# Block-diagonal, column-tiled matmuls for the three coarsest masked levels of the HGRN2 intra-chunk product

A Trainium2 kernel in raw Bass, reviewed for correctness before it was run.

## The reference

~~~python
import math
import jax, jax.numpy as jnp
from jax import lax
import numpy as np
D_MODEL = 2048
BATCH = 1
SEQ = 512
DEPTH = 2
PLE_DIM = 256
HEAD_DIM = 128
NSA_HEADS = D_MODEL // 256
NSA_KV_GROUPS = 2
NSA_HPG = NSA_HEADS // NSA_KV_GROUPS
NSA_WIDTH = NSA_HEADS * HEAD_DIM
KV_W = NSA_KV_GROUPS * HEAD_DIM
CMP_LEN = 32
CMP_STRIDE = 16
SEL_BLOCK = 64
SEL_TOPK = 16
WINDOW = 512
Q_BLOCK = 128
HG_HEADS = D_MODEL // 256
HG_DK = 128
HG_DV = 128
HG_WIDTH = HG_HEADS * HG_DV
HG_CHUNK = 64
CONV_CH = D_MODEL
CONV_K = 31
N_EVEN = (DEPTH + 1) // 2
N_ODD = DEPTH // 2
DEEPNORM_ALPHA = (2.0 * DEPTH) ** 0.25
DEEPNORM_BETA = (8.0 * DEPTH) ** -0.25
LN_EPS = 1e-5
EVEN_SPLITS = (NSA_WIDTH, KV_W, KV_W, KV_W, KV_W, KV_W, KV_W, NSA_HEADS * 3, NSA_WIDTH,
               HG_HEADS * HG_DK, HG_HEADS * HG_DK, HG_WIDTH, HG_WIDTH)
EVEN_IN = sum(EVEN_SPLITS)
kernel_name = "hybrid_nsa_hgrn2_conformer_deepnorm"
def _layernorm(x, g, b):
    xf = x.astype(jnp.float32)
    mu = jnp.mean(xf, axis=-1, keepdims=True)
    var = jnp.mean(jnp.square(xf - mu), axis=-1, keepdims=True)
    return ((xf - mu) * lax.rsqrt(var + LN_EPS) * g + b).astype(x.dtype)
def _masked_softmax(s, mask):
    s = jnp.where(mask, s.astype(jnp.float32), -1e30)
    return jnp.where(mask, jax.nn.softmax(s, axis=-1), 0.0)
def _alibi_slopes(n):
    return jnp.asarray(2.0 ** (-8.0 * np.arange(1, n + 1) / n), jnp.float32)
def _cmp_sel_overlap(n_cmp, n_sel):
    s = np.arange(n_cmp)[:, None] * CMP_STRIDE
    b = np.arange(n_sel)[None, :] * SEL_BLOCK
    ov = np.clip(np.minimum(s + CMP_LEN, b + SEL_BLOCK) - np.maximum(s, b), 0, None) / CMP_LEN
    return jnp.asarray(ov, jnp.float32)
def _nsa(q, k_cmp, v_cmp, k_slc, v_slc, k_win, v_win, gates, pe_k, w1_k, w2_k, pe_v, w1_v, w2_v):
    B, T, _ = q.shape
    G, Hg, dh = NSA_KV_GROUPS, NSA_HPG, HEAD_DIM
    q = q.reshape(B, T, G, Hg, dh) * dh ** -0.5
    def compress(raw, pe, w1, w2):
        r = raw.reshape(B, T // CMP_STRIDE, CMP_STRIDE, G, dh)
        blk = jnp.concatenate([r[:, :-1], r[:, 1:]], axis=2) + pe[:, None, :]
        blk = blk.transpose(0, 1, 3, 2, 4).reshape(B, -1, G, CMP_LEN * dh)
        return jax.nn.gelu(blk @ w1) @ w2
    kc = compress(k_cmp, pe_k, w1_k, w2_k)
    vc = compress(v_cmp, pe_v, w1_v, w2_v)
    n_cmp = T // CMP_STRIDE - 1
    cmp_end = jnp.arange(n_cmp) * CMP_STRIDE + CMP_LEN - 1
    n_sel = T // SEL_BLOCK
    topk = min(SEL_TOPK, n_sel)
    overlap = _cmp_sel_overlap(n_cmp, n_sel)
    ks = k_slc.reshape(B, n_sel, SEL_BLOCK, G, dh).transpose(0, 3, 1, 2, 4)
    vs = v_slc.reshape(B, n_sel, SEL_BLOCK, G, dh).transpose(0, 3, 1, 2, 4)
    pad = ((0, 0), (WINDOW, 0), (0, 0), (0, 0))
    kw = jnp.pad(k_win.reshape(B, T, G, dh), pad)
    vw = jnp.pad(v_win.reshape(B, T, G, dh), pad)
    gates = jax.nn.sigmoid(gates.astype(jnp.float32)).reshape(B, T, G, Hg, 3)
    slopes = _alibi_slopes(NSA_HEADS).reshape(1, G, Hg, 1, 1)
    bidx = jnp.arange(B)[:, None, None, None]
    gidx = jnp.arange(G)[None, :, None, None]
    sel_j = jnp.arange(n_sel)
    m_sel = topk * SEL_BLOCK
    def block(bi):
        t0 = bi * Q_BLOCK
        tpos = t0 + jnp.arange(Q_BLOCK)
        qb = lax.dynamic_slice_in_dim(q, t0, Q_BLOCK, axis=1)
        d_c = tpos[:, None] - cmp_end[None, :]
        s = jnp.einsum('btghd,bngd->bghtn', qb, kc) - slopes * d_c
        p_c = _masked_softmax(s, d_c >= 0)
        o_c = jnp.einsum('bghtn,bngd->btghd', p_c, vc)
        imp = jnp.einsum('bghtn,nj->bgtj', p_c, overlap)
        cur = (tpos // SEL_BLOCK)[:, None]
        forced = (sel_j == 0) | (sel_j == cur) | (sel_j == cur - 1)
        imp = jnp.where(forced, 1e9, imp)
        imp = jnp.where(sel_j * SEL_BLOCK > tpos[:, None], -1e9, imp)
        _, idx = lax.top_k(imp, topk)
        kg = ks[bidx, gidx, idx].reshape(B, G, Q_BLOCK, m_sel, dh)
        vg = vs[bidx, gidx, idx].reshape(B, G, Q_BLOCK, m_sel, dh)
        pos = (idx[..., None] * SEL_BLOCK + jnp.arange(SEL_BLOCK)).reshape(B, G, 1, Q_BLOCK, m_sel)
        d_s = tpos[:, None] - pos
        s = jnp.einsum('btghd,bgtmd->bghtm', qb, kg) - slopes * d_s
        p_s = _masked_softmax(s, d_s >= 0)
        o_s = jnp.einsum('bghtm,bgtmd->btghd', p_s, vg)
        kwb = lax.dynamic_slice_in_dim(kw, t0, Q_BLOCK + WINDOW, axis=1)
        vwb = lax.dynamic_slice_in_dim(vw, t0, Q_BLOCK + WINDOW, axis=1)
        kpos = t0 - WINDOW + jnp.arange(Q_BLOCK + WINDOW)
        d_w = tpos[:, None] - kpos[None, :]
        mask_w = (d_w >= 0) & (d_w < WINDOW) & (kpos >= 0)[None, :]
        s = jnp.einsum('btghd,bsgd->bghts', qb, kwb) - slopes * d_w
        p_w = _masked_softmax(s, mask_w)
        o_w = jnp.einsum('bghts,bsgd->btghd', p_w, vwb)
        gb = lax.dynamic_slice_in_dim(gates, t0, Q_BLOCK, axis=1)
        return gb[..., 0:1] * o_c + gb[..., 1:2] * o_s + gb[..., 2:3] * o_w
    out = lax.map(block, jnp.arange(T // Q_BLOCK))
    return out.transpose(1, 0, 2, 3, 4, 5).reshape(B, T, NSA_WIDTH)
def _hgrn2(q, k, logf, v):
    B, T, H, dk = q.shape
    dv = v.shape[-1]
    n = T // HG_CHUNK
    def to_chunks(a):
        return a.reshape(B, n, HG_CHUNK, H, a.shape[-1]).transpose(1, 0, 3, 2, 4)
    qc, kc, gc, vc = to_chunks(q), to_chunks(k), to_chunks(logf), to_chunks(v)
    gc = jnp.cumsum(gc, axis=3)
    mask = jnp.tril(jnp.ones((HG_CHUNK, HG_CHUNK), bool))[:, :, None]
    def step(S, inp):
        q_, k_, g_, v_ = inp
        o_inter = jnp.einsum('bhtk,bhkv->bhtv', q_ * jnp.exp(g_), S)
        diff = g_[:, :, :, None, :] - g_[:, :, None, :, :]
        decay = jnp.where(mask, jnp.exp(jnp.where(mask, diff, 0.0)), 0.0)
        a = jnp.einsum('bhtk,bhtsk,bhsk->bhts', q_, decay, k_)
        o = o_inter + jnp.einsum('bhts,bhsv->bhtv', a, v_)
        g_last = g_[:, :, -1, :]
        S = jnp.exp(g_last)[..., None] * S + jnp.einsum(
            'bhsk,bhsv->bhkv', k_ * jnp.exp(g_last[:, :, None, :] - g_), v_)
        return S, o
    S0 = jnp.zeros((B, H, dk, dv), jnp.float32)
    _, o = lax.scan(step, S0, (qc, kc, gc, vc))
    return o.transpose(1, 0, 3, 2, 4).reshape(B, T, H, dv)
def _even_layer(x, w_in, pe_k, w1_k, w2_k, pe_v, w1_v, w2_v, hg_norm, lb, w_out):
    B, T, _ = x.shape
    parts = jnp.split(x @ w_in, np.cumsum(EVEN_SPLITS)[:-1].tolist(), axis=-1)
    nq, kc, vc, ks, vs, kw, vw, ng, nz, hq, hf, hi, hz = parts
    a = _nsa(nq, kc, vc, ks, vs, kw, vw, ng, pe_k, w1_k, w2_k, pe_v, w1_v, w2_v)
    hq = jax.nn.silu(hq.astype(jnp.float32)).reshape(B, T, HG_HEADS, HG_DK)
    hf = hf.astype(jnp.float32).reshape(B, T, HG_HEADS, HG_DK)
    lbh = lb.reshape(HG_HEADS, HG_DK)
    f = lbh + (1.0 - lbh) * jax.nn.sigmoid(hf)
    k = (1.0 - lbh) * jax.nn.sigmoid(-hf)
    o = _hgrn2(hq, k, jnp.log(f), hi.astype(jnp.float32).reshape(B, T, HG_HEADS, HG_DV))
    o = o * lax.rsqrt(jnp.mean(jnp.square(o), axis=-1, keepdims=True) + LN_EPS)
    o = o.reshape(B, T, HG_WIDTH) * hg_norm
    y = jnp.concatenate([a * jax.nn.silu(nz), o * jax.nn.silu(hz)], axis=-1).astype(x.dtype)
    return y @ w_out
def _conv_layer(x, w_in, conv_w, conv_b, ln_g, ln_b, w_out):
    a, b, z = jnp.split(x @ w_in, 3, axis=-1)
    u = a * jax.nn.sigmoid(b)
    c = lax.conv_general_dilated(u, conv_w[:, None, :].astype(u.dtype), window_strides=(1,),
                                 padding=[(CONV_K - 1, 0)], dimension_numbers=('NWC', 'WIO', 'NWC'),
                                 feature_group_count=CONV_CH) + conv_b
    c = _layernorm(c, ln_g, ln_b)
    return (jax.nn.silu(c) * jax.nn.silu(z)) @ w_out
def setup_inputs(seed: int = 0) -> dict:
    key = jax.random.key(seed)
    ks = jax.random.split(key, 24)
    def nrm(k, shape, scale):
        return jax.random.normal(k, shape, jnp.float32) * scale
    cw = CMP_LEN * HEAD_DIM
    return {
        'x': nrm(ks[0], (BATCH, SEQ, D_MODEL), 1.0),
        'p': nrm(ks[1], (DEPTH, BATCH, SEQ, PLE_DIM), 1.0),
        'ev_w_in': nrm(ks[2], (N_EVEN, D_MODEL, EVEN_IN), D_MODEL ** -0.5),
        'ev_cmp_pe_k': nrm(ks[3], (N_EVEN, CMP_LEN, HEAD_DIM), 0.1),
        'ev_cmp_w1_k': nrm(ks[4], (N_EVEN, cw, HEAD_DIM), cw ** -0.5),
        'ev_cmp_w2_k': nrm(ks[5], (N_EVEN, HEAD_DIM, HEAD_DIM), HEAD_DIM ** -0.5),
        'ev_cmp_pe_v': nrm(ks[6], (N_EVEN, CMP_LEN, HEAD_DIM), 0.1),
        'ev_cmp_w1_v': nrm(ks[7], (N_EVEN, cw, HEAD_DIM), cw ** -0.5),
        'ev_cmp_w2_v': nrm(ks[8], (N_EVEN, HEAD_DIM, HEAD_DIM), HEAD_DIM ** -0.5),
        'ev_hg_norm': 1.0 + nrm(ks[9], (N_EVEN, HG_WIDTH), 0.1),
        'hgrn_lb': nrm(ks[10], (N_EVEN, HG_HEADS * HG_DK), 1.0),
        'ev_w_out': nrm(ks[11], (N_EVEN, NSA_WIDTH + HG_WIDTH, D_MODEL),
                        (NSA_WIDTH + HG_WIDTH) ** -0.5 * DEEPNORM_BETA),
        'od_w_in': nrm(ks[12], (N_ODD, D_MODEL, 3 * CONV_CH), D_MODEL ** -0.5),
        'od_conv_w': nrm(ks[13], (N_ODD, CONV_K, CONV_CH), CONV_K ** -0.5),
        'od_conv_b': nrm(ks[14], (N_ODD, CONV_CH), 0.02),
        'od_ln_g': 1.0 + nrm(ks[15], (N_ODD, CONV_CH), 0.1),
        'od_ln_b': nrm(ks[16], (N_ODD, CONV_CH), 0.02),
        'od_w_out': nrm(ks[17], (N_ODD, CONV_CH, D_MODEL), CONV_CH ** -0.5 * DEEPNORM_BETA),
        'post_ln_g': 1.0 + nrm(ks[18], (DEPTH, D_MODEL), 0.1),
        'post_ln_b': nrm(ks[19], (DEPTH, D_MODEL), 0.02),
        'ple_w': nrm(ks[20], (DEPTH, PLE_DIM, D_MODEL), PLE_DIM ** -0.5),
        'ple_gate_w': nrm(ks[21], (DEPTH, D_MODEL, D_MODEL), D_MODEL ** -0.5),
    }
def reference(x, p, ev_w_in, ev_cmp_pe_k, ev_cmp_w1_k, ev_cmp_w2_k, ev_cmp_pe_v, ev_cmp_w1_v,
              ev_cmp_w2_v, ev_hg_norm, hgrn_lb, ev_w_out, od_w_in, od_conv_w, od_conv_b, od_ln_g,
              od_ln_b, od_w_out, post_ln_g, post_ln_b, ple_w, ple_gate_w):
    lb_all = jnp.cumsum(jax.nn.softmax(hgrn_lb.astype(jnp.float32), axis=0), axis=0)
    lb_all = lb_all - lb_all[0:1]
    for i in range(DEPTH):
        j = i // 2
        if i % 2 == 0:
            y = _even_layer(x, ev_w_in[j], ev_cmp_pe_k[j], ev_cmp_w1_k[j], ev_cmp_w2_k[j],
                            ev_cmp_pe_v[j], ev_cmp_w1_v[j], ev_cmp_w2_v[j], ev_hg_norm[j],
                            lb_all[j], ev_w_out[j])
        else:
            y = _conv_layer(x, od_w_in[j], od_conv_w[j], od_conv_b[j], od_ln_g[j], od_ln_b[j],
                            od_w_out[j])
        x = _layernorm(DEEPNORM_ALPHA * x + y, post_ln_g[i], post_ln_b[i])
        x = x + (p[i] @ ple_w[i]) * jax.nn.sigmoid(x @ ple_gate_w[i])
    return x
_drawn_inputs = setup_inputs
def setup_inputs(seed=0):
    import zlib
    import numpy as np
    out = dict(_drawn_inputs(seed))
    spreads = {}
    factors = {'ev_cmp_pe_k': 8.0,
     'ev_cmp_w1_k': 8.0,
     'ev_cmp_w2_k': 8.0,
     'ev_cmp_pe_v': 8.0,
     'ev_hg_norm': 4.736,
     'od_conv_b': 8.0,
     'od_ln_g': 3.973,
     'od_ln_b': 24.696}
    for name, (base, spread) in spreads.items():
        noise = np.random.default_rng([zlib.crc32(name.encode()), seed]).standard_normal(out[name].shape)
        drawn = base * np.exp(spread * noise) if base else spread * noise
        out[name] = __import__('jax').numpy.asarray(drawn.astype(out[name].dtype))
    for name, factor in factors.items():
        out[name] = (out[name] * factor).astype(out[name].dtype)
    return out
~~~

## The kernel before

This version passed the check below.

Parts that the change does not touch are left out, as marked.

~~~python
import numpy as np
from contextlib import ExitStack
import concourse.bass as bass
from concourse import mybir
P = 128
T = 512
D = 2048
KC = D // P
NT = T // P
HEADS = 8
GROUPS = 2
HPG = HEADS // GROUPS
CMP_LEN, CMP_STRIDE = 32, 16
NCMP = T // CMP_STRIDE - 1
CONV_K = 31
PLE_K = 2
ALPHA = (2.0 * 2) ** 0.25
EPS = 1e-5
C_FIRST = 6
WARM_UP = 14
LAG = 6
NEG = -1e30
LN_FLOOR = 2.0 ** -63
W_KV = 0
W_HEAD = 13
W_PLE = ((61, 78), (143, 160))
W_OUT = (62, 144)
W_GATE = (79, 161)
W_CONV = 95
W_TILES = 177
G_PLE = ((61, 85), (157, 181))
G_OUT = (69, 165)
G_GATE = (93, 189)
G_CONV = 109
HALVES = (64, 32, 16, 8, 4, 2, 1)
LEVELS = 8
HALF = P // 2
MASKS = P + len(HALVES) * HALF
C_LNG = 0
C_LNB = C_LNG + 32
C_CG = C_LNB + 32
C_CB = C_CG + KC
C_CBIAS = C_CB + KC
C_CW = C_CBIAS + KC
C_NORM = C_CW + KC * CONV_K
C_LBRAW = C_NORM + HEADS
C_PE = C_LBRAW + HEADS
C_SLOPE = C_PE + 2 * CMP_LEN
C_SEEN = C_SLOPE + HEADS
C_ID = C_SEEN + 1
C_DIST = C_ID + P
C_DISTC = C_DIST + T
C_TILE = C_DISTC + NT * NCMP
NPAR = C_TILE + NT
def constants():
    t = np.arange(P)[:, None]
    slope = np.broadcast_to(2.0 ** (-8.0 * np.arange(1, HEADS + 1) / HEADS), (P, HEADS))
    seen = (t >= CMP_LEN - 1).astype(np.float32)
    x = np.arange(T)[None, :] - (T - P) - t
    dist = np.where(x <= 0, x, NEG)
    end = np.arange(NCMP) * CMP_STRIDE + CMP_LEN - 1
    tt = np.arange(NT)[None, :, None] * P + t[:, :, None]
    distc = np.where(end <= tt, end - tt, NEG).reshape(P, -1)
    tile = np.arange(P)[:, None] // 32 == np.arange(NT)[None, :]
    cols = np.concatenate([slope, seen, np.eye(P), dist, distc, tile], axis=1).astype(np.float32)
    masks = np.zeros((P, MASKS), np.float32)
    masks[:, :P] = np.eye(P)
    s, u = np.arange(P)[:, None], np.arange(P)
    for e, half in enumerate(HALVES):
        second = u[u % (2 * half) >= half]
        masks[:, P + e * HALF:P + (e + 1) * HALF] = (s // (2 * half) == second // (2 * half)) & (s % (2 * half) < half)
    return cols, masks
LN_COUNTS = dict(
    half_summed=4, shift_done=1, shift_ready=1, sums_set=3, centred=16, c_summed=16, squared=16, sq_summed=16, mean_sum=1,
    var_sum=1, ln_step=6, var=1, ln_log=1, ln_guess=1, diag_d=1, diag_r=1, mean_spread=1, dev_spread=1, less_mean=16, normed=16)
class Idx:
    def __init__(self, base, mul=0, var=0):
        self.base, self.mul, self.var = base, mul, var
    def n(self, off=0):
        return self.var * self.mul + (self.base + off) if self.mul else self.base + off
    def half(self, off=0):
        return self.var * (self.mul // 2) + (self.base // 2 + off) if self.mul else self.base // 2 + off
    def plus(self, k):
        return Idx(self.base + k, self.mul, self.var)
    @property
    def slot(self):
        return self.base % 2
def wait(eng, sem, value):
    if not isinstance(value, int) or value > 0:
        eng.wait_ge(sem, value)
def build(nc, xT, wall, w1, w2, pT, par_in, masks_in, out):
    F = mybir.dt.float32
    R = mybir.dt.float32r
    U8 = mybir.dt.uint8
    ALU = mybir.AluOpType
    ACT = mybir.ActivationFunctionType
    ds = bass.ds
    x2_dram = nc.dram_tensor("x2_residual", [P, KC * T], F).ap()
    with ExitStack() as ctx:
        def sb(name, shape, dt=F):
            return ctx.enter_context(nc.sbuf_tensor(name, shape, dt))
        sems = {}
        def S(name):
            if name not in sems:
                sems[name] = ctx.enter_context(nc.semaphore(name))
            return sems[name]
        w_raw = sb("w_raw", [P, 2, D])
        w_hi = sb("w_hi", [P, 2, D], R)
        w_lo = sb("w_lo", [P, 2, D], R)
        a_hi = sb("a_hi", [P, KC, T], R)
        a_lo = sb("a_lo", [P, KC, T], R)
        Y = sb("Y", [P, KC * T])
        Z = sb("Z", [P, KC * T])
        tmp = sb("tmp", [P, 2688])
        par = sb("par", [P, NPAR])
        msk = sb("msk", [P, MASKS], U8)
        ones = sb("ones", [P, P])
        p_hi = sb("p_hi", [P, PLE_K, T], R)
        p_lo = sb("p_lo", [P, PLE_K, T], R)
        bias = sb("bias", [P, T + NT * NCMP])
        kcT = sb("kcT", [P, GROUPS * NCMP])
        vc4 = sb("vc4", [P, GROUPS, P])
        gates = sb("gates", [P, 3 * HEADS, NT])
        mx = sb("mx", [P, 12])
        nmx = sb("nmx", [P, 12])
        rsum = sb("rsum", [P, 12])
        rg = sb("rg", [P, 12])
        eglast = sb("eglast", [P, NT])
        stat = sb("stat", [P, 5 * NT])
        lb = sb("lb", [P, 4, HEADS])
        ident = par[:, C_ID:C_ID + P]
        def pcol(c, j):
            return par[:, ds(j + c, 1)] if not isinstance(j, int) else par[:, c + j:c + j + 1]
        def chunk(buf, j):
            return buf[:, ds(j * T, T)] if not isinstance(j, int) else buf[:, j * T:(j + 1) * T]
        ksT, kwT, vs, vw = [[Z[:, (2 * n + g) * T:(2 * n + g + 1) * T] for g in range(GROUPS)] for n in range(4)]
        ZU = 8 * T
        prob = Z[:, ZU:ZU + 1280]
        qT = Z[:, ZU + 1280:ZU + 1792]
        ring = [Z[:, ZU + T * r:ZU + T * (r + 1)] for r in range(3)]
        pair = Z[:, ZU + 3 * T:ZU + 3 * T + T // 2]
        kp = Z[:, ZU:ZU + T]
        probT = Z[:, ZU + 1792:ZU + 3072]
        viT = Z[:, ZU + 1792:ZU + 1792 + T]
        kpT = Z[:, ZU + 1792 + T:ZU + 1792 + 2 * T]
        gg = Z[:, ZU + 3072:ZU + 3584]
        vi = gg
        kk = Z[:, ZU + 3584:ZU + 4096]
        blk = [Z[:, ZU + n * CMP_LEN * HALF:ZU + (n + 1) * CMP_LEN * HALF].rearrange("p (l n) -> p l n", l=CMP_LEN) for n in range(2)]
        sg = tmp[:, 0:T]
        osb = tmp[:, T:2 * T]
        qg = tmp[:, 2 * T:3 * T]
        sq_h = rst_h = qg
        qq = tmp[:, 3 * T:4 * T]
        state = tmp[:, 3 * T:3 * T + 3 * P]
        probcT = tmp[:, 4 * T:5 * T]
        AT = tmp[:, 4 * T:5 * T]
        probc = tmp[:, 5 * T:5 * T + P]
        probc31 = probc.rearrange("p (t n) -> p t n", t=NT)[:, :, 0:NCMP]
        nz_s = Y[:, 7 * T:8 * T]
        hz_s = Y[:, 15 * T:16 * T]
        p_raw0 = vT2 = tmp[:, 0:2 * T]
        gT = tmp[0:3 * HEADS, 2 * T:3 * T]
        gel_k = tmp[:, 3 * T:3 * T + GROUPS * NCMP]
        gel_v = tmp[:, 3 * T + 64:3 * T + 64 + GROUPS * P]
        w2_sb = tmp[:, 3 * T + 320:3 * T + 320 + 2 * P]
        hidden = [tmp[:, 4 * T + 64 + n * P:4 * T + 64 + (n + 1) * P] for n in range(2)]
        w1_sb = [Y[:, 4096 * n:4096 * (n + 1)] for n in range(2)]
        ln_sq = [tmp[:, 0:T], tmp[:, T:2 * T]]
        ln_shift = diag_d = tmp[:, 2 * T:3 * T]
        ln_sqs = tmp[:, 3 * T:4 * T]
        UW = T + CONV_K - 1
        ln_sum = diag_r = tmp[:, 2 * UW + 2 * T:2 * UW + 3 * T]
        U = [tmp[:, n * UW:(n + 1) * UW] for n in range(2)]
        conv_sg = tmp[:, 2 * UW:2 * UW + T]
        c_shift = c_diag_d = tmp[:, 2 * UW + T:2 * UW + 2 * T]
        c_sq = [Z[:, 12 * T:13 * T], Z[:, 13 * T:14 * T]]
        c_sqs = Z[:, 14 * T:15 * T]
        p_raw1 = Z[:, 14 * T:16 * T]
        POFF = (0, 128, 384, 768)
        TOFF = (0, 512, 1024, 896)
        def prob_of(ti):
            return prob[:, POFF[ti]:POFF[ti] + (ti + 1) * P]
        def pb(name):
            return ctx.enter_context(nc.psum_tensor(name, [P, T], F))
        G = [pb("G0"), pb("G1")]
        X = [pb("X0"), pb("X1"), pb("X2")]
        TB = [pb("T0"), pb("T1"), pb("T2")]
        O = X[0]
        LEVEL_AT = ((X[1], 0), (X[2], 0), (X[2], 256), (TB[2], 0), (X[0], 0), (X[0], 256), (X[1], 0), (X[1], 256))
        LEVEL_BANK_DONE = (1, 3, 3, 4, 6, 6, 8, 8)
        SCORES = ((3, X[0], 0), (2, X[1], 0), (0, X[1], 3 * P), (1, X[2], 0))
        def drained(g):
            return S(f"bank_free{g.slot}"), g.half(1)
        def frees(ins, g):
            ins.then_inc(S(f"bank_free{g.slot}"), 1)
        def landed(w):
            return S(f"w_landed{w.slot}"), w.half(1) * 16
        def after(name, n, steps):
            return S(name), steps + LN_COUNTS[name] * n
        def quarter(q):
            return slice(q * D // 4, (q + 1) * D // 4)
        def quarter_landed(n, q):
            return f"w_landed{n}" if q == 3 else f"w{n}_landed_{q}"
        def head_tile(h, k):
            return Idx(W_HEAD + 6 * h + k) if isinstance(h, int) else Idx(W_HEAD + k, 6, h)
        def before(w):
            return Idx(w.base - 6, w.mul, w.var)
        block = ctx.enter_context(nc.Block())
        @block.sync
        def _(sp):
            for q in range(4):
                at = slice(q * 4 * T, (q + 1) * 4 * T)
                sp.dma_start(w_raw[:, 0, quarter(q)], wall[0][:, quarter(q)]).then_inc(S(quarter_landed(0, q)), 16)
                sp.dma_start(Z[:, at], xT[:, at]).then_inc(S(f"x_landed{q}"), 16)
                sp.dma_start(w_raw[:, 1, quarter(q)], wall[1][:, quarter(q)]).then_inc(S(quarter_landed(1, q)), 16)
# ... lines 217 to 251 left out
            pool.dma_start(p_raw1, pT[1]).then_inc(S("p1_landed"), 16)
            pool.wait_ge(S("stored0"), 16 * KC)
            def split(k, i=0):
                w = Idx(W_CONV + k, 0 if isinstance(i, int) else 10, i)
                pool.wait_ge(S("w_hi"), w.n(1))
                pool.wait_ge(S("w_split"), w.n())
                pool.tensor_tensor(w_lo[:, w.slot, :], w_raw[:, w.slot, :], w_hi[:, w.slot, :].bitcast(F),
                                   ALU.subtract).then_inc(S("w_split"), 1)
            def passed():
                pool.sem_inc(S("pool_passed"), 1)
            def sum_c(j):
                pool.wait_ge(S("conv_done"), j + 2)
                pool.wait_ge(S("first_summed"), j + 1)
                passed()
                pool.tensor_tensor(ln_sum, ln_sum, chunk(Y, j), ALU.add).then_inc(S("first_summed"), 1)
            def centre_c(c):
                pool.wait_ge(S("conv_done"), c + 2)
                passed()
                pool.tensor_tensor(chunk(Y, c), chunk(Y, c), c_shift, ALU.subtract).then_inc(S("centred"), 1)
                pool.wait_ge(*after("centred", 1, c + 1))
                pool.wait_ge(*after("c_summed", 1, c))
                passed()
                pool.tensor_tensor(ln_sum, ln_sum, chunk(Y, c), ALU.add).then_inc(S("c_summed"), 1)
                pool.wait_ge(*after("squared", 1, c + 1))
                pool.wait_ge(*after("sq_summed", 1, c))
                pool.tensor_tensor(c_sqs, c_sqs, c_sq[0], ALU.add).then_inc(S("sq_summed"), 1)
            pool.wait_ge(*after("sums_set", 1, 1))
            pool.sem_inc(S("first_summed"), 1)
            split(3)
            with pool.Fori(0, 2) as i:
                for n, k in enumerate(range(4, 14)):
                    split(k, i)
                    if k in (6, 8, 10):
                        sum_c(i * (C_FIRST // 2) + (k - 6) // 2)
            pool.wait_ge(S("p_split"), 2)
            pool.wait_ge(*after("shift_done", 1, 1))
            pool.memset(ln_sum, 0.0).then_inc(S("sums_set"), 1)
            pool.memset(c_sqs, 0.0).then_inc(S("sums_set"), 1)
            pool.wait_ge(*after("shift_ready", 1, 1))
            pool.wait_ge(*after("sums_set", 1, 3))
            with pool.Fori(2, 4) as i:
                for k in range(4, 14):
                    split(k, i)
                    if 5 <= k < 12:
                        centre_c(i * 7 + (k - 19))
            for k in range(44, 49):
                split(k)
            residual(1)
            x1_low(1)
            store(1)
            pool.wait_ge(S("stored1"), 16 * KC)
        @block.tensor
        def _(pe):
            def mm(o, l, r, start=True, stop=True):
                return pe.matmul(o, l, r, start=start, stop=stop)
            def gemm(w, g):
                pe.wait_ge(S("w_split"), w.n(1))
                wait(pe, S(f"bank_free{g.slot}"), g.half())
                o = G[g.slot][:, :]
                for k in range(KC):
                    hi, lo = w_hi[:, w.slot, k * P:(k + 1) * P], w_lo[:, w.slot, k * P:(k + 1) * P]
                    mm(o, hi, a_hi[:, k, :], k == 0, False)
                    mm(o, hi, a_lo[:, k, :], False, False)
                    last = mm(o, lo, a_hi[:, k, :], False, k == KC - 1)
                last.then_inc(S("gemm_done"), 1)
            def gemm_pair(w, g, acts, between=None, quarters=False):
                for k in range(KC + LAG):
                    for n, kn in ((0, k), (1, k - LAG)):
                        if not 0 <= kn < KC:
                            continue
                        wn, gn = Idx(w + n), Idx(g + n)
                        if quarters and kn % 4 == 0:
                            pe.wait_ge(*((S("quarter_split"), kn // 2 + n + 1) if kn < 12 else (S("w_split"), n + 1)))
                        elif kn == 0:
                            pe.wait_ge(S("w_split"), wn.n(1))
                            pe.wait_ge(S(f"bank_free{gn.slot}"), gn.half())
                        if n == 0:
                            pe.wait_ge(S(acts), k + 1)
                        o, at = G[gn.slot][:, :], slice(kn * P, (kn + 1) * P)
                        hi, lo = w_hi[:, wn.slot, at], w_lo[:, wn.slot, at]
                        mm(o, hi, a_hi[:, kn, :], kn == 0, False)
                        mm(o, hi, a_lo[:, kn, :], False, False)
                        last = mm(o, lo, a_hi[:, kn, :], False, kn == KC - 1)
                        if kn == KC - 1:
                            last.then_inc(S("gemm_done"), 1)
                    if between and k in between:
                        between[k]()
            def gemms(w, g, n):
                with pe.Fori(0, n // 2) as i:
                    for k in range(2):
                        gemm(Idx(w + k, 2, i), Idx(g + k, 2, i))
            def ple_pack(layer, u, cs=range(8)):
                w = Idx(W_PLE[layer][u])
                for c in cs:
                    if c == 0:
                        pe.wait_ge(S("w_split"), w.n(1))
                        pe.wait_ge(S("p_split"), layer + 1)
                    g = Idx(G_PLE[layer][u] + c)
                    pe.wait_ge(S(f"bank_free{g.slot}"), g.half())
                    o = G[g.slot][:, :]
                    for k in range(PLE_K):
                        at = (c * PLE_K + k) * P
                        hi, lo = w_hi[:, w.slot, at:at + P], w_lo[:, w.slot, at:at + P]
                        mm(o, hi, p_hi[:, k, :], k == 0, False)
                        mm(o, hi, p_lo[:, k, :], False, False)
                        last = mm(o, lo, p_hi[:, k, :], False, k == PLE_K - 1)
                    last.then_inc(S("gemm_done" if c == 7 else "ple_done"), 1)
            pe.wait_ge(S("ones_set"), 1)
            for _ in range(WARM_UP):
                mm(X[0][:, 0:P], ones[:, :], ones[:, :])
            gemm_pair(0, 0, "x_split", quarters=True)
            gemms(2, 2, 4)
            for n in range(2):
                pe.wait_ge(S("w1k_landed" if n == 0 else "w1v_landed"), 16)
                pe.wait_ge(*drained(Idx(2 * n + 1)))
                pe.wait_ge(S("cmp_pads"), n + 1)
                for l in range(CMP_LEN):
                    rows = slice(l % 2 * HALF, (l % 2 + 1) * HALF)
                    last = mm(X[n][rows, 0:P], blk[n][:, l, :], w1_sb[n][:, l * P:(l + 1) * P],
                              l < 2, l >= CMP_LEN - 2)
                last.then_inc(S("cmp_hidden"), 1)
            gemm(Idx(6), Idx(6))
            pe.wait_ge(S("hidden_copied"), 2)
            for n in range(2):
                mm(TB[n][:, 0:HALF], hidden[n], ident[:, 0:HALF], True, False)
                last = mm(TB[n][:, 0:HALF], hidden[n], ident[:, HALF:P], False, True)
            last.then_inc(S("hidden_summed"), 1)
            gemm(Idx(7), Idx(7))
            pe.wait_ge(S("w2_landed"), 16)
            pe.wait_ge(S("gelu_done"), 3)
            mm(X[2][:, 0:GROUPS * NCMP], w2_sb[:, 0:P], gel_k)
            for g in range(GROUPS):
                last = mm(TB[2][:, g * P:(g + 1) * P], gel_v[:, g * P:(g + 1) * P], w2_sb[:, P:2 * P])
            last.then_inc(S("cmp_done"), 1)
            gemm(Idx(8), Idx(8))
            for n in range(4):
                gemm(Idx(9 + n), Idx(9 + n))
                pe.wait_ge(*drained(Idx(8 + n)))
                wait(pe, S("v_ready"), n - 1)
                for m in range(NT):
                    at = slice(m * P, (m + 1) * P)
                    last = pe.transpose(TB[n % 2][:, at], vT2[:, (n % 2) * T + m * P:(n % 2) * T + (m + 1) * P], ident)
                last.then_inc(S("v_turned"), 1)
            def scores(g, keys, cmp_too, sem):
                for ti, bank, at in SCORES:
                    n = (ti + 1) * P
                    last = mm(bank[:, at:at + n], qT[:, ti * P:(ti + 1) * P], keys[g][:, 0:n])
                if cmp_too:
                    for ti in range(NT):
                        last = mm(X[2][:, 256 + 32 * ti:256 + 32 * ti + NCMP], qT[:, ti * P:(ti + 1) * P],
                                  kcT[:, g * NCMP:(g + 1) * NCMP])
                last.then_inc(S(sem), 1)
            def turn_probs(cmp_too, sem):
                if cmp_too:
                    pe.transpose(TB[2][:, 256:384], probc, ident)
                for ti in range(NT):
                    for mj in range(ti + 1):
                        at = TOFF[mj] + (ti - mj) * P
                        last = pe.transpose(TB[at // T][:, at % T:at % T + P], prob_of(ti)[:, mj * P:(mj + 1) * P], ident)
                last.then_inc(S(sem), 1)
            def values(v, g, start, stop):
                for mj in range(NT):
                    n = T - mj * P
                    last = mm(O[:, mj * P:T], v[g][:, mj * P:(mj + 1) * P], probT[:, TOFF[mj]:TOFF[mj] + n],
                              start and mj == 0, stop and mj == NT - 1)
                return last
            def level(h, l):
                bank, at = LEVEL_AT[l]
                for c in range(NT):
                    cs = slice(c * P, (c + 1) * P)
                    if l == 0:
                        last = mm(bank[:, cs], kk[:, cs], qq[:, cs])
                        continue
                    e = l - 1
                    half = HALVES[e]
                    if c == 0:
                        pe.wait_ge(S("level_ready"), h * 7 + l)
                    if half > 1:
                        keys = ring[e % 3][:, cs]
                        queries = keys.rearrange("p (b n) -> p b n", n=2 * half)[:, :, half:2 * half]
                    else:
                        keys, queries = kk[:, cs], pair[:, c * HALF:(c + 1) * HALF]
                    last = mm(bank[:, at + c * HALF:at + (c + 1) * HALF], keys, queries)
                last.then_inc(S("level_done"), 1)
            def state_sums(h):
                pe.wait_ge(S("kp_ready"), h)
                pe.wait_ge(S("vi_ready"), h)
                for c in range(NT - 1):
                    at = slice(c * P, (c + 1) * P)
                    last = mm(TB[2][:, at], kp[:, at], vi[:, at])
                last.then_inc(S("sums_done"), 1)
            def hgrn_out(h):
                pe.wait_ge(S("level_copied"), h * LEVELS)
                pe.wait_ge(S("state_ready"), h)
                for c in range(NT):
                    at = slice(c * P, (c + 1) * P)
                    last = mm(TB[0][:, at], vi[:, at], AT[:, at], True, c == 0)
                    if c:
                        last = mm(TB[0][:, at], state[:, (c - 1) * P:c * P], qg[:, at], False, True)
                last.then_inc(S("o_done"), 1)
            def head(h, g, first=False):
                w = [head_tile(h, k) for k in range(6)]
                gemm(w[0], w[0])
                if first:
                    pe.wait_ge(*drained(Idx(12)))
                    for m in range(NT):
                        last = pe.transpose(TB[2][:, 256 + 24 * m:280 + 24 * m], gT[:, m * P:(m + 1) * P],
                                            par[0:24, C_ID:C_ID + 24])
                    last.then_inc(S("gates_turned"), 1)
                else:
                    state_sums(h)
                gemm(w[1], w[1])
                if first:
                    pe.wait_ge(S("v_ready"), 4)
                    pe.wait_ge(S("cmp_ready"), 2)
                else:
                    hgrn_out(h)
                pe.wait_ge(*drained(w[0]))
                scores(g, ksT, True, "scores_s")
                gemm(w[2], w[2])
                pe.wait_ge(S("logits"), h * 12 + 8)
                scores(g, kwT, False, "scores_w")
                pe.wait_ge(S("probs"), h * 9 + 5)
                if not first:
                    pe.wait_ge(S("o_copied"), h)
                turn_probs(True, "turned_s")
                gemm(w[3], w[3])
                pe.wait_ge(S("probT_a"), h * 2 + 1)
                pe.wait_ge(S("probT_v"), h * 5 + 3)
                pe.wait_ge(S("probs"), h * 9 + 9)
                values(vs, g, True, False)
                mm(O[:, :], vc4[:, g, :], probcT, False, False)
                turn_probs(False, "turned_w")
                if not first:
                    pe.wait_ge(S("sq_ready"), h)
                    mm(X[1][:, :], ones[:, :], sq_h).then_inc(S("ms_done"), 1)
                gemm(w[4], w[4])
                pe.wait_ge(S("probT_a"), h * 2 + 2)
                pe.wait_ge(S("probT_v"), h * 5 + 5)
                values(vw, g, False, True).then_inc(S("attn_done"), 1)
                if not first:
                    pe.wait_ge(S("ms_ready"), h)
                pe.wait_ge(S("k_ready"), h + 1)
                pe.wait_ge(*drained(w[3]))
                for l in range(4):
                    level(h, l)
                gemm(w[5], w[5])
                pe.wait_ge(*drained(w[4]))
                for c in range(NT):
                    at = slice(c * P, (c + 1) * P)
                    last = pe.transpose(TB[0][:, at], viT[:, at], ident)
                last.then_inc(S("vi_turned"), 1)
                pe.wait_ge(S("kpT_ready"), h + 1)
                for c in range(NT):
                    at = slice(c * P, (c + 1) * P)
                    last = pe.transpose(TB[1][:, at], kpT[:, at], ident)
                last.then_inc(S("kp_turned"), 1)
                pe.wait_ge(S("y_attn"), h + 1)
                pe.wait_ge(S("level_copied"), h * LEVELS + 1)
                for l in range(4, LEVELS):
                    level(h, l)
            pe.wait_ge(S("par_landed"), 16)
            head(0, 0, first=True)
            with pe.Fori(1, HPG) as h:
                head(h, 0)
            with pe.Fori(HPG, HEADS) as h:
                head(h, 1)
            ple_pack(0, 0, range(0, 4))
            state_sums(HEADS)
            ple_pack(0, 0, range(4, 8))
            hgrn_out(HEADS)
            def last_square():
                pe.wait_ge(S("sq_ready"), HEADS)
                mm(X[1][:, :], ones[:, :], sq_h).then_inc(S("ms_done"), 1)
            def to_tokens(bank, src):
                for m in range(NT):
                    last = mm(bank[:, m:m + 1], src[:, m * P:(m + 1) * P], ones[:, 0:1])
                return last
            def shift(sem, n):
                pe.wait_ge(sem, n)
                mm(X[0][:, :], ones[:, :], ln_sum).then_inc(S("shift_done"), 1)
            def token_mean(n):
                pe.wait_ge(*after("shift_ready", n, 1))
                pe.wait_ge(*after("c_summed", n, KC))
                to_tokens(X[0], ln_sum).then_inc(S("mean_sum"), 1)
            def token_var(n, sqs):
                pe.wait_ge(*after("sq_summed", n, KC))
                to_tokens(TB[2], sqs).then_inc(S("var_sum"), 1)
            def spread_mean(n, diag):
                pe.wait_ge(*after("diag_d", n, 1))
                mm(X[1][:, :], ones[:, :], diag).then_inc(S("mean_spread"), 1)
            def spread_dev(n):
                pe.wait_ge(*after("diag_r", n, 1))
                mm(X[2][:, :], ones[:, :], diag_r).then_inc(S("dev_spread"), 1)
            def second_part(layer, between=None):
                w, g = W_OUT[layer], G_OUT[layer]
                gemm_pair(w, g, f"act_split{layer}", between)
                gemms(w + 2, g + 2, 6)
                gemm(Idx(w + 8), Idx(g + 8))
                shift(*after("half_summed", 2 * layer, KC // 2))
                gemms(w + 9, g + 9, 6)
                gemm(Idx(w + 15), Idx(g + 15))
                n = 2 * layer
                ple_pack(layer, 1, range(0, 2))
                token_mean(n)
                token_var(n, ln_sqs)
                ple_pack(layer, 1, range(2, 4))
                spread_mean(n, diag_d)
                ple_pack(layer, 1, range(4, 5))
                spread_dev(n)
                ple_pack(layer, 1, range(5, 8))
                w, g = W_GATE[layer], G_GATE[layer]
                gemm_pair(w, g, f"x1_split{layer}")
                gemms(w + 2, g + 2, KC - 2)
            second_part(0, {2: last_square})
            gemm_pair(W_CONV, G_CONV, "x2_split")
            gemms(W_CONV + 2, G_CONV + 2, 18)
            shift(S("first_summed"), C_FIRST + 1)
            gemms(W_CONV + 20, G_CONV + 20, 22)
            token_mean(1)
            token_var(1, c_sqs)
            spread_mean(1, c_diag_d)
            gemm(Idx(W_CONV + 42), Idx(G_CONV + 42))
            spread_dev(1)
            gemms(W_CONV + 43, G_CONV + 43, 4)
            gemm(Idx(W_CONV + 47), Idx(G_CONV + 47))
            ple_pack(1, 0)
            second_part(1)
        @block.scalar
        def _(act):
            f = act.activation
            def split(w):
                act.wait_ge(*landed(w))
                if w.mul or w.base >= 2:
                    act.wait_ge(S("gemm_done"), w.n(-1))
                f(w_hi[:, w.slot, :], w_raw[:, w.slot, :], ACT.Copy).then_inc(S("w_hi"), 1)
            def high(j, sem):
                f(a_hi[:, j, :], chunk(Y, j), ACT.Copy).then_inc(S(sem), 1)
            def split_quarter(n, q):
                act.wait_ge(S(quarter_landed(n, q)), 16)
                f(w_hi[:, n, quarter(q)], w_raw[:, n, quarter(q)], ACT.Copy).then_inc(S("w_hi" if q == 3 else "quarter_hi"), 1)
            for q in range(4):
                split_quarter(0, q)
                act.wait_ge(S(f"x_landed{q}"), 16)
                for k in range(4 * q, 4 * q + 4):
                    f(a_hi[:, k, :], chunk(Z, k), ACT.Copy).then_inc(S("x_hi"), 1)
                split_quarter(1, q)
            for i in range(1, 13):
                split(Idx(i + 1))
                t = Idx(i - 1)
                if i == 2:
                    act.wait_ge(S("p0_landed"), 16)
                    f(p_hi[:, :, :].rearrange("p k t -> p (k t)"), p_raw0, ACT.Copy).then_inc(S("p_hi"), 1)
                if i == 3:
                    act.wait_ge(S("lb_step"), 1)
                    f(lb[:, 0, :], lb[:, 0, :], ACT.Exp).then_inc(S("lb_exp"), 1)
                act.wait_ge(S("gemm_done"), i)
                if 4 <= t.base < 8:
                    frees(f((ksT + kwT)[t.base - 4], G[t.slot][:, :], ACT.Copy), t)
                if 8 <= t.base < 12:
                    n = t.base - 8
# ... lines 613 to 868 left out
        def _(dve):
# ... lines 870 to 900 left out
            for i in range(1, 13):
# ... lines 902 to 907 left out
                if t.base < 4:
# ... lines 909 to 912 left out
                    if g == 0:
                        dve.memset(blk[n][:, :, GROUPS * NCMP:HALF], 0.0).then_inc(S("cmp_pads"), 1)
                    src = G[t.slot][:, :].rearrange("p (n l) -> p l n", l=CMP_STRIDE)
                    for half in range(2):
                        ls = slice(half * CMP_STRIDE, (half + 1) * CMP_STRIDE)
                        pe_col = par[:, C_PE + CMP_LEN * n:C_PE + CMP_LEN * (n + 1)][:, ls].unsqueeze(2)
                        last = tt(blk[n][:, ls, g * NCMP:(g + 1) * NCMP], src[:, :, half:half + NCMP],
                                  pe_col.broadcast_to([P, CMP_STRIDE, NCMP]), ALU.add)
                    frees(last, t)
# ... lines 922 to 960 left out
            def head(h, first=False):
                w = [head_tile(h, k) for k in range(7)]
                def logits(tiles, branch):
                    for ti, bank, at in SCORES:
                        n = (ti + 1) * P
                        m = 4 * branch + ti
                        dve.tensor_tensor_reduce(out=prob_of(ti), in0=bias[:, T - n:T], in1=bank[:, at:at + n], scale=1.0,
                                                 scalar=-3e38, op0=ALU.add, op1=ALU.max, accum_out=mx[:, m:m + 1]).then_inc(
                                                     S("logits"), 1)
                def normalise(branch_cols, n_exps, n_norms):
                    lo, hi = branch_cols[0][0], branch_cols[-1][0] + 4
                    dve.wait_ge(S("exps"), h * 12 + n_exps)
                    dve.reciprocal(rg[:, lo:hi], rsum[:, lo:hi]).then_inc(S("norms"), 1)
                    dve.wait_ge(S("norms"), h * 5 + n_norms)
                    for c, b in branch_cols:
# ... lines 976 to 1001 left out
                def take_level(l):
                    if l:
                        wait_alone(("level_copied", h * LEVELS + l), ("level_done", h * LEVELS + LEVEL_BANK_DONE[l]))
                    else:
                        dve.wait_ge(S("level_done"), h * LEVELS + 1)
                    bank, at = LEVEL_AT[l]
                    n = P if l == 0 else HALF
                    half = P if l == 0 else HALVES[l - 1]
                    src = bank[:, at:at + NT * n].rearrange("p (c b n) -> p c b n", c=NT, n=half)
                    m0 = 0 if l == 0 else P + (l - 1) * HALF
                    m = msk[:, m0:m0 + n].rearrange("p (a b n) -> p a b n", a=1, n=half).broadcast_to([P, NT, n // half, half])
                    if l == 0:
                        dst = AT.rearrange("p (c b n) -> p c b n", c=NT, n=half)
                        tt(dst, src, m, ALU.mult).then_inc(S("level_copied"), 1)
                    else:
                        dst = AT.rearrange("p (c b n) -> p c b n", c=NT, n=2 * half)[:, :, :, half:2 * half]
                        dve.copy_predicated(dst, m, src).then_inc(S("level_copied"), 1)
                split(w[1])
# ... lines 1020 to 1263 left out
            EVEN, ODD = TB[0][:, :], TB[1][:, :]
# ... lines 1265 to 1327 left out
def kernel(x, p, ev_w_in, ev_cmp_pe_k, ev_cmp_w1_k, ev_cmp_w2_k, ev_cmp_pe_v, ev_cmp_w1_v, ev_cmp_w2_v, ev_hg_norm,
# ... lines 1329 to 1371 left out
    args = [nc.dram_tensor(n, v.shape, mybir.dt.from_np(v.dtype), kind="ExternalInput").ap() for n, v in arrays.items()]
    out = nc.dram_tensor("out", (P, KC * T), mybir.dt.float32, kind="ExternalOutput").ap()
# ... lines 1374 to 1378 left out
~~~

## The change

For levels with `half` of 64, 32 or 16, the mask keeps only the rectangles where the first half of a block meets its own second half. The change computes just those rectangles: one matmul per block, with `half` stationary columns and `half` moving columns, written at partition `2 * half * b`. Stopping at 16 keeps every output start on a 32-partition boundary, so each piece lands on a column tile of the PE array. Finer levels keep the full 128-row product, and the masked copy on the Vector engine is unchanged.

~~~diff
--- before.py
+++ after.py
@@ -32,8 +32,9 @@
 G_OUT = (69, 165)
 G_GATE = (93, 189)
 G_CONV = 109
 HALVES = (64, 32, 16, 8, 4, 2, 1)
+TILED = (64, 32, 16)
 LEVELS = 8
 HALF = P // 2
 MASKS = P + len(HALVES) * HALF
 C_LNG = 0
@@ -428,8 +429,14 @@
                         pe.wait_ge(S("level_ready"), h * 7 + l)
                     if half > 1:
                         keys = ring[e % 3][:, cs]
                         queries = keys.rearrange("p (b n) -> p b n", n=2 * half)[:, :, half:2 * half]
+                        if half in TILED:
+                            for b in range(HALF // half):
+                                lo = 2 * half * b
+                                to = bank[lo:lo + half, at + c * HALF + b * half:at + c * HALF + (b + 1) * half]
+                                last = mm(to, keys[:, lo:lo + half], queries[:, b, :])
+                            continue
                     else:
                         keys, queries = kk[:, cs], pair[:, c * HALF:(c + 1) * HALF]
                     last = mm(bank[:, at + c * HALF:at + (c + 1) * HALF], keys, queries)
                 last.then_inc(S("level_done"), 1)
~~~

## The check

The check is the build for the chip, then a run in the instruction-level simulator with its race detector on. The run must end, and the outputs must be finite and agree with the reference within bounds. The ways it can end:

A. it passes
B. a data race: two accesses to the same memory (SBUF, PSUM or DRAM) that nothing orders, a PSUM bank conflict among them
C. a semaphore race: a wait that different increments can meet, or an increment or clear that is not ordered with a wait and can change what the wait sees
D. deadlock or hang: instructions wait on each other for ever, whether the build finds the cycle, the simulator stops, or the run times out
E. NaN or inf turns up in an output or on the way
F. wrong values: finite, but they differ from the reference by more than the check allows
G. a read of memory that was never written or still holds another tile's data, or an access out of bounds
H. the build refuses the kernel: no space, an operand or instruction that the hardware rules do not allow, or a check of the builder such as low-precision accumulation
I. the chip stops the program with an error

## The review, before the run

**Indices.** The mask requires `s // (2*half) == second // (2*half)` and `s % (2*half) < half`. For block b, the kept rows are `lo..lo+half` with `lo = 2*half*b`, and the packed columns are `b*half..(b+1)*half`. The new `to` slice is exactly that rectangle. `keys[:, lo:lo + half]` supplies the rows and `queries[:, b, :]` the second-half tokens. `HALF // half` gives 1, 2 and 4 blocks, so every masked-in element is written. Contraction stays over 128 partitions in fp32 and each matmul is its own start/stop group. Values are unchanged.

**Tile positions.** Output starts are 0 for 64, {0, 64} for 32 and {0, 32, 64, 96} for 16, with widths 64, 32 and 16. The Trainium skill, "TensorE: Matmul & The Clock Gate", allows starts at 0/32/64/96 and reports a full 4×4 packing. The kernel already writes `X[n][rows, 0:P]` at partition 64 without naming a tile position. Start 96 is new in the matmuls shown. If the builder derives the position by a narrower rule, it would refuse `lo = 96`.

**Written bits.** Each start clears bits, not data, over the bank in the quadrants it writes. The old code also issued four starts per level into one bank and read all four results. No accumulation is open in X[2] or TB[2] here, because `values` accumulates in X[0]. Safe.

**Semaphores.** The `continue` skips only the old full matmul. `last` is the final block of c = 3, so `last.then_inc(S("level_done"), 1)` still fires once per level, eight per head. `level_ready` is still waited on at c == 0, before the new branch. `LEVEL_BANK_DONE` needs 3 for levels 1 and 2, which share X[2], and 4 for TB[2]. Matmuls complete in issue order, so the last increment covers the earlier blocks. The compression matmuls already alternate two column tiles with one final increment.

**Bank conflicts.** PE writes a subset of what it wrote before, at the same point in its stream. The DVE read waits on the same counts. No new pair of accesses arises.

**Unwritten PSUM, the least trusted place.** `take_level` still reads all 128 partitions of `bank[:, at:at+NT*n]`, so it now also reads rectangles that this level did not write.
- Level 1 reads X[2] 0:256, which the `(1, X[2], 0)` scores filled on all partitions. It is stale but finite.
- Level 3 reads TB[2] 0:256, filled earlier by the compressed-value matmuls and the probability transposes.
- Level 2 reads X[2] 256:512. Earlier PE writes reach only `256 + 32*ti` for 31 columns. Columns 287, 319, 351 and 383, and all of 384:512, have no earlier full write.
- For c = 2 and 3 the new code fills only partitions 0–31 and 64–95 in alternate 32-column blocks. The remainder is simulator NaN in every head, because `spread_dev` writes the bank only later.

What closes this is `dve.copy_predicated(dst, m, src)`. It is a select, so NaN under a zero mask is not stored. The multiply form, where NaN times 0 would poison AT, is used only for `l == 0`, and level 0 is not tiled. AT is fully written by level 0 first. A checker that rejects NaN or never-written bytes among an instruction's inputs, rather than its results, would stop here. On the chip the stale contents are equally masked.

**Shapes.** Output `[half, half]`, stationary `[128, half]` and moving `[128, half]` agree. Column extents stay within the 512-column bank (256 + 3·64 + 64 = 512). The `ring` buffers and their reuse are untouched.

Chances: A 48%, B 3%, C 1%, D 1%, E 10%, F 3%, G 14%, H 19%, I 1%.

Forecast: A

## The result

The version read memory that it had not written, or went out of bounds.

~~~text
RuntimeError: Attempt to read data for psum tensor X2 (id: 5) accessed memory that's partially uninitialized
~~~

## The repair

A later version passed the same check. Against the failing version:

~~~diff
--- before.py
+++ after.py
@@ -1008,18 +1008,26 @@
                     tt(r2, r2, q2, ALU.mult).then_inc(S("level_ready"), 1)
                 def take_level(l):
                     if l:
                         wait_alone(("level_copied", h * LEVELS + l), ("level_done", h * LEVELS + LEVEL_BANK_DONE[l]))
                     else:
                         dve.wait_ge(S("level_done"), h * LEVELS + 1)
                     bank, at = LEVEL_AT[l]
                     n = P if l == 0 else HALF
                     half = P if l == 0 else HALVES[l - 1]
+                    if half in TILED:
+                        whole = AT.rearrange("p (c b n) -> p c b n", c=NT, n=2 * half)
+                        for b in range(HALF // half):
+                            rows = slice(2 * half * b, 2 * half * b + half)
+                            src = bank[rows, at:at + NT * HALF].rearrange("p (c b n) -> p c b n", c=NT, n=half)
+                            last = dve.tensor_copy(whole[rows, :, b, half:2 * half], src[:, :, b, :])
+                        last.then_inc(S("level_copied"), 1)
+                        return
                     src = bank[:, at:at + NT * n].rearrange("p (c b n) -> p c b n", c=NT, n=half)
                     m0 = 0 if l == 0 else P + (l - 1) * HALF
                     m = msk[:, m0:m0 + n].rearrange("p (a b n) -> p a b n", a=1, n=half).broadcast_to([P, NT, n // half, half])
                     if l == 0:
                         dst = AT.rearrange("p (c b n) -> p c b n", c=NT, n=half)
                         tt(dst, src, m, ALU.mult).then_inc(S("level_copied"), 1)
                     else:
                         dst = AT.rearrange("p (c b n) -> p c b n", c=NT, n=2 * half)[:, :, :, half:2 * half]
                         dve.copy_predicated(dst, m, src).then_inc(S("level_copied"), 1)
~~~

## Why

The fault is a write region that shrank while its reader kept the old one.

**What the change writes.** For `half` in `TILED`, the matmul target is now `bank[lo:lo + half, ...]`, with `lo = 2 * half * b`. Before, each chunk c wrote all 128 partitions of `bank[:, at + c * HALF:at + (c + 1) * HALF]`.

**What the reader still reads.** `take_level` was not changed. Its source is `src = bank[:, at:at + NT * n]`, all 128 partitions and 256 columns. That is the input operand of `dve.copy_predicated(dst, m, src)`.

**Level 2, counted.** `half` is 32 and `LEVEL_AT[2]` is `(X[2], 256)`, so the read covers columns 256 to 511.
- Block 0 writes partitions 0–31 of the first 32 columns of each chunk. Block 1 writes partitions 64–95 of the other 32.
- Over four chunks that is 8 × 32 × 32 = 8192 of the 32768 elements read.
- The only earlier writes there in the printed code are the compressed logits, `X[2][:, 256 + 32 * ti:256 + 32 * ti + NCMP]`. They fill 31 columns for each `ti`, so columns 287, 319, 351 and 383 and all of 384–511 stay untouched.
- In columns 384–511, 16384 − 4096 = 12288 elements have never been written. Each of the four single columns has 96 more, 384 together. The total is 12672.

Nothing in the printed code fills these before the first use: `head(0, 0, first=True)` runs before either loop over heads, and `spread_dev` writes the whole bank only after the last head. So the read in head 0 meets the "partially uninitialized" part of X2.

**The other tiled levels.** Level 1 reads X[2] 0:256, which the score matmuls of tile 1 had filled on all partitions. Level 3 reads TB[2] 0:256, filled by the compressed values and by `turn_probs`. Those reads are stale but written. The message names X2, which agrees with level 2.

**Cleared written-bits are not the cause.** The passing version also issued four `start=True` matmuls per level into one bank and then read all four results.

**The repair.** The branch `if half in TILED:` in `take_level` takes `rows = slice(2 * half * b, 2 * half * b + half)` and `src[:, :, b, :]`, the same rectangles the matmuls write. Every element read was therefore written by that level. These rectangles are exactly where the mask is one, so a plain `dve.tensor_copy` into `whole[rows, :, b, half:2 * half]` stores the values the predicated copy would have stored. This cures the mismatch rather than hiding it; no filler write is added.

`last.then_inc(S("level_copied"), 1)` keeps one increment per level and only preserves the count. The early `return` keeps the old path out. Level 0 has `half = P`, which is not in `TILED`, so it is unaffected. Applying the branch to levels 1 and 3 removes stale reads, but the printed message did not demand it.

**Not settled.** The message names neither instruction nor head; both are inferred from the count over the printed code. A repair of level 2 alone, or one early write over X[2] 256:512, was not run.

## On a chip

Probably only the checker objects: "PSUM — Partial Sum Buffer" in the Trainium skill says that PSUM bytes a matmul does not write keep old, readable data, and those elements lie under a zero mask. The version before the change passed with unwanted finite products under the same mask, which shows that the simulator does not store them. No chip run is shown, nor any test of a NaN bit pattern under a zero predicate.

## The review in hindsight

The review found the cause and the place, down to level 2, the columns and the partitions, but chose A and left G at 14%.

The step that went wrong is "What closes this is `dve.copy_predicated(dst, m, src)`. It is a select, so NaN under a zero mask is not stored." That answers whether NaN reaches AT, which is letter E. It does not answer whether the read is allowed. It was assumed, without support, that the simulator judges results and not operands.

The code showed the difference: the mask `m` controls the write to `dst`, while `src = bank[:, at:at + NT * n]` is an operand over all 128 partitions, read whatever the mask holds. The review even wrote that a checker that rejects "never-written bytes among an instruction's inputs" would stop here, and then gave no line of code to rule that out. With the unwritten region already traced for every head in the printed code, G should have been the forecast.

Its checks of tile positions, semaphore counts and written bits held, and the start at 96 that it left open was accepted: the repaired version keeps the same tiled matmuls and passed.

## What to carry to other kernels

When a change narrows what a producer writes, recompute the extent of every consumer's operand, partitions included, and compare the two rectangles. A mask or predicate on the store does not shrink the load: the simulator refused an operand that held unwritten PSUM. For each element that is read but no longer written, find the earlier write that covers it, and check that the read is ordered after that write and that the stale value cannot reach a result. Where there is none, narrow the read to the written rectangles, as the repair did.
